# A change to a kernel

A Trainium2 kernel in raw Bass. Each change is traced through the code before it is run; then its result is given, and at the end why.

## The inputs

From the reference program:

~~~python
D_MODEL = 1024
BATCH = 1
SEQ = 1024
DEPTH = 2
GRID_W = 64
CTX_LEN = 256
D_MIX = D_MODEL
HEAD_DIM = 64
A_WIDTH = D_MIX // 2
A_HEADS = A_WIDTH // HEAD_DIM
A_KV_HEADS = A_HEADS // 4
A_GROUP = A_HEADS // A_KV_HEADS
B_WIDTH = D_MIX // 4
B_GROUPS = B_WIDTH // HEAD_DIM
CHUNK = 128
C_WIDTH = D_MIX // 4
C_HEADS = C_WIDTH // HEAD_DIM
C_QK_DIM = HEAD_DIM // 2
D_FF = 256 * ((8 * D_MODEL // 3 + 255) // 256)
CONV_W = 3
Q_BLOCK = 128
ROPE_THETA = 10000.0
EPS = 1e-6
N_MOD = 6
IN_SIZES = (A_WIDTH, A_KV_HEADS * HEAD_DIM, A_KV_HEADS * HEAD_DIM,
            B_WIDTH, B_WIDTH,
            C_WIDTH, C_WIDTH, C_WIDTH)
IN_SPLITS = tuple(int(s) for s in np.cumsum(IN_SIZES)[:-1])
D_IN = int(sum(IN_SIZES))
kernel_name = "hybrid_headgroup_dit_block"
_drawn_inputs = setup_inputs
def setup_inputs(seed: int = 0) -> dict:
    key = jax.random.key(seed)
    ks = jax.random.split(key, 26)
    nrm = lambda k, shp: jax.random.normal(k, shp, jnp.float32)
    L, D = DEPTH, D_MODEL
    return {
        "x": nrm(ks[0], (BATCH, SEQ, D)),
        "c": nrm(ks[1], (BATCH, D)),
        "ctx": nrm(ks[2], (BATCH, CTX_LEN, D)),
        "c_ctx": nrm(ks[3], (D,)),
        "w_mod": nrm(ks[4], (L, D, N_MOD * D)) * (0.5 * D ** -0.5),
        "b_mod": nrm(ks[5], (L, N_MOD * D)) * 0.01,
        "g_pre_mix": 1.0 + 0.02 * nrm(ks[6], (L, D)),
        "g_post_mix": 1.0 + 0.02 * nrm(ks[7], (L, D)),
        "w_in": nrm(ks[8], (L, D, D_IN)) * D ** -0.5,
        "gq_a": 1.0 + 0.02 * nrm(ks[9], (L, HEAD_DIM)),
        "gk_a": 1.0 + 0.02 * nrm(ks[10], (L, HEAD_DIM)),
        "gv_b": 1.0 + 0.02 * nrm(ks[11], (L, B_WIDTH)),
        "w_s": nrm(ks[12], (L, B_GROUPS, CHUNK, CHUNK)) * CHUNK ** -0.5,
        "b_s": nrm(ks[13], (L, B_GROUPS, CHUNK)) * 0.02,
        "lam_q1": nrm(ks[14], (L, C_QK_DIM)) * 0.1,
        "lam_k1": nrm(ks[15], (L, C_QK_DIM)) * 0.1,
        "lam_q2": nrm(ks[16], (L, C_QK_DIM)) * 0.1,
        "lam_k2": nrm(ks[17], (L, C_QK_DIM)) * 0.1,
        "g_sub_c": 1.0 + 0.02 * nrm(ks[18], (L, HEAD_DIM)),
        "w_out": nrm(ks[19], (L, D_MIX, D)) * D_MIX ** -0.5,
        "g_pre_ffn": 1.0 + 0.02 * nrm(ks[20], (L, D)),
        "g_post_ffn": 1.0 + 0.02 * nrm(ks[21], (L, D)),
        "w_up": nrm(ks[22], (L, D, 2 * D_FF)) * D ** -0.5,
        "w_conv": nrm(ks[23], (L, CONV_W, 2 * D_FF)) * CONV_W ** -0.5,
        "b_conv": nrm(ks[24], (L, 2 * D_FF)) * 0.02,
        "w_down": nrm(ks[25], (L, D_FF, D)) * D_FF ** -0.5,
    }
def setup_inputs(seed=0):
    import zlib
    import numpy as np
    out = dict(_drawn_inputs(seed))
    spreads = {}
    factors = {'g_pre_mix': 6.336,
     'g_post_mix': 6.464,
     'gq_a': 8.0,
     'gk_a': 8.0,
     'gv_b': 8.0,
     'b_s': 8.0,
     'lam_q1': 8.0,
     'lam_k1': 6.3,
     'lam_q2': 5.409,
     'lam_k2': 3.505,
     'g_sub_c': 55.915,
     'g_pre_ffn': 5.271,
     'g_post_ffn': 7.007,
     'b_conv': 5.467}
    for name, (base, spread) in spreads.items():
        noise = np.random.default_rng([zlib.crc32(name.encode()), seed]).standard_normal(out[name].shape)
        drawn = base * np.exp(spread * noise) if base else spread * noise
        out[name] = __import__('jax').numpy.asarray(drawn.astype(out[name].dtype))
    for name, factor in factors.items():
        out[name] = (out[name] * factor).astype(out[name].dtype)
    return out
~~~

## The kernel

This version passes the check below. Parts that the changes do not touch are left out, as marked.

~~~python
from contextlib import ExitStack
import numpy as np
import concourse.bass as bass
from concourse import mybir
F32 = mybir.dt.float32
F32R = mybir.dt.float32r
ALU = mybir.AluOpType
ACT = mybir.ActivationFunctionType
AX = mybir.AxisListType.X
P = 128
DEPTH = 2
D = 1024
SEQ = 1024
CTX_LEN = 256
GRID_W = 64
HD = 64
AH = 8
AKV = 2
BW = 256
BG = BW // HD
CH = 4
CD = HD // 2
DFF = 2816
D_IN = 2048
N_MOD = 6
EPS = 1e-6
ROPE_THETA = 10000.0
KD = D // P
CT = CTX_LEN // P
NT = (CTX_LEN + SEQ) // P
NF = DFF // P
# ... lines 32 to 36 left out
KV_N = 768
# ... lines 38 to 44 left out
V_TAP = V_GFFN + KD
V_BCONV = V_TAP + 3 * 2 * NF
# ... lines 47 to 52 left out
    for width, at in ((HD, 0), (CD, HD)):
# ... lines 54 to 62 left out
def skewed(e, n, stages, ahead):
    last = max(lag for lag, _ in stages)
    assert ahead % 2 == 0 and n % 2 == 0 and ahead >= last
    for s in range(ahead):
        for lag, stage in stages:
            if 0 <= s - lag < n:
                stage(s - lag, (s - lag) % 2)
    with e.Fori(0, (n - ahead) // 2) as i:
        for u in range(2):
            for lag, stage in stages:
                stage(i * 2 + (ahead + u - lag), (u - lag) % 2)
    for s in range(n, n + last):
        for lag, stage in stages:
            if 0 <= s - lag < n:
                stage(s - lag, (s - lag) % 2)
def pair(r, u):
    return (r - u) // 2
def first_layer_tile(ctx_v, x_v):
    return lambda t: ctx_v[t] if isinstance(t, int) and t < CT else x_v[t - CT]
# ... lines 82 to 85 left out
class Phase:
# ... lines 87 to 90 left out
    def __exit__(self, *a):
        self.ctx.__exit__(*a)
        if self.sems and a[0] is None:
            self.nc.clear_and_free_semaphores(self.sems)
            self.nc.all_engine_barrier()
    def sb(self, name, shape, dt=F32):
        return self.ctx.enter_context(self.nc.sbuf_tensor(f"{self.name}_{name}", shape, dt))
    def ps(self, name, shape, dt=F32):
        return self.ctx.enter_context(self.nc.psum_tensor(f"{self.name}_{name}", shape, dt))
    def sem(self, name):
# ... lines 101 to 128 stand in the diff
        self.xn = ph.sb("xn", [P, 2, D])
        self.ss, self.ms, self.rs = (ph.sb(f"nt_{n}", [P, 2]) for n in ("ss", "ms", "rs"))
# ... lines 131 to 135 left out
        self.turned = ph.sem("nt_turned")
        self.mod_done = ph.sem("nt_mod_done")
        self.hi_done = ph.sem("nt_hi_done")
        self.lo_done = ph.sem("nt_lo_done")
        self.stored = [ph.sem("hT_stored0"), ph.sem("hT_stored1")]
    def credits(self, e, engine):
        if engine == "tensor":
            e.sem_inc(self.turned, 4)
        if engine == "vector":
            e.sem_inc(self.mod_done, 8)
            e.sem_inc(self.lo_done, 2)
# ... lines 147 to 149 left out
    def scalar_norm(self, e, r, u, x):
        e.wait_ge(self.turned, r * 2 + 2)
# ... lines 152 to 159 left out
    def tensor_turn(self, e, r, u):
        e.wait_ge(self.xn_done, r + 3)
        for k in range(KD):
            if k % 4 == 0:
                e.wait_ge(self.mod_done, r * 8 + k + 4)
            ins = e.transpose(self.tp[:, k, :], self.xn[:, u, k * P:(k + 1) * P], self.c.ident[:, :])
# ... lines 166 to 174 left out
    def scalar_hi(self, e, r, u, q, used=None):
        e.wait_ge(self.mod_done, r * 8 + 16)
        e.wait_ge(self.stored[u], q * 16 + 16)
        if used is not None:
            e.wait_ge(used, r + 1)
        e.copy(self.hs[:, u, 0], self.hf[:, u]).then_inc(self.hi_done, 1)
# ... lines 181 to 191 left out
def modulation_phase(nc, c_in, c_ctx, w_mod, b_mod, mod_d):
    CW, GRP = 512, 4
    NG = N_MOD * D // (CW * GRP)
    RING = 4
    with Phase(nc, "mod") as ph:
# ... lines 197 to 199 left out
        bias = ph.sb("bias", [P, DEPTH * NG, CW])
# ... lines 201 to 256 left out
def setup_phase(nc, l, c, inp, mod_d, ident_in):
    with Phase(nc, f"set{l}") as ph:
# ... lines 259 to 265 left out
        turn = ph.ps("turn", [P, 8, P])
        loaded, turned, vec_done, lam_done, exp_done, zeroed, chain = (
            ph.sem(n) for n in ("loaded", "turned", "vec_done", "lam_done", "exp_done", "zeroed", "chain"))
# ... lines 269 to 274 left out
        pieces = []
        for at, src in sources:
# ... lines 277 to 301 left out
        def _(e):
# ... lines 303 to 305 left out
            for g in range(BG):
                ins = e.transpose(turn[:, 4 + g, :], ws[:, g, :], c.ident[:, :])
# ... lines 308 to 342 left out
def norm_phase(nc, l, c, x_of, hT_d):
    with Phase(nc, f"nm{l}") as ph:
        nt = NormTurn(ph, c, 0, hT_d, 0)
# ... lines 346 to 349 left out
        def _(e):
            nt.credits(e, "sync")
            def load(r, u):
                e.wait_ge(nt.xn_done, r + 1)
                e.dma_start(x[:, u, :], x_of(r)).then_inc(x_in[u], 16)
            load(0, 0)
            load(1, 1)
            with e.Fori(0, NT // 2 - 1) as i:
                for u in range(2):
                    load(i * 2 + (2 + u), u)
                    nt.sync_store(e, i * 2 + u, u)
            for u in range(2):
                nt.sync_store(e, NT - 2 + u, u)
            nt.sync_end(e, NT)
        @block.scalar
        def _(e):
            e.sem_inc(nt.xn_done, 2)
# ... lines 367 to 373 stand in the diff
        @block.tensor
        def _(e):
            nt.credits(e, "tensor")
            skewed(e, NT, [(1, lambda r, u: nt.tensor_turn(e, r, u))], 4)
        @block.vector
        def _(e):
            nt.credits(e, "vector")
            def mod(r, u):
                nt.vector_mod(e, r, u, CTXV if isinstance(r, int) and r < CT else LATV)
                nt.vector_lo(e, r, u)
            skewed(e, NT, [(1, mod)], 4)
def kv_phase(nc, l, c, w_in, hT_d, rope_in):
    with Phase(nc, f"kv{l}") as ph:
        w = SplitLoad(ph, w_in, KV_COLS, KV_N)
        hs = ph.sb("hs", [P, 2, 2, KD, P], F32R)
        rope = ph.sb("rope", [P, NT, 2, HD + CD])
        kv = ph.ps("kv", [P, 2, 1024])
        raw = ph.sb("raw", [P, 2, KV_N])
# ... lines 392 to 404 left out
        turned = ph.sem("k_turned")
# ... lines 406 to 408 left out
        def _(e):
            def load(r, u):
                e.wait_ge(mm_done, r + 1)
                e.dma_start(hs[:, u].bitcast(F32), hT_d[r]).then_inc(h_in[u], 16)
# ... lines 413 to 420 left out
        def _(e):
            e.sem_inc(raw_done, 2)
            e.sem_inc(evac, 2)
            def evacuate(r, u):
                e.wait_ge(mm_done, r + 3)
                e.wait_ge(post, r * POST + POST)
                e.wait_ge(cpost, r * CPOST + CPOST)
                e.copy(raw[:, u, :], kv[:, u, 0:KV_N]).then_inc(raw_done, 1)
# ... lines 429 to 436 left out
        def _(e):
            e.sem_inc(cpost, 2 * CPOST)
            def post_c(r, u):
# ... lines 440 to 443 left out
                kc = raw[:, u, KC0:KC0 + CH * 2 * CD].rearrange("p (s d) -> p s d", d=CD)
                rope_steps(e, cpost, at, kc, kcr[:, u], ca[:, :, :], cb[:, :, :],
                           rope[:, r, 0, HD:], rope[:, r, 1, HD:], 2 * CH, CD)
                e.tensor_copy(c.v[:, r, 0:AKV, :], raw[:, u, VA0:VA0 + AKV * HD].rearrange("p (h d) -> p h d", d=HD)).then_inc(cpost, 1)
                e.tensor_copy(c.v[:, r, AKV:, :], raw[:, u, VC0:VC0 + CH * HD].rearrange("p (h d) -> p h d", d=HD)).then_inc(cpost, 1)
# ... lines 449 to 454 left out
            skewed(e, NT, [(1, stats_k), (1, post_c)], 2)
        @block.tensor
        def _(e):
# ... lines 458 to 469 stand in the diff
            def keys_turn(r, u):
                e.wait_ge(post, r * POST + 3 * POST)
                for g in range(3):
                    e.wait_ge(evac, r * 3 + (g + 1))
                    for j in range(4):
                        ins = e.transpose(tp[:, (u + g) % 2, j, :], st[:, u, 4 * g + j, :].bitcast(F32), c.ident[:, :])
                    ins.then_inc(turned, 1)
            skewed(e, NT, [(2, keys_turn), (0, project)], 2)
        @block.vector
        def _(e):
            e.sem_inc(post, 2 * POST)
            def post_k(r, u):
# ... lines 482 to 484 left out
                ka = raw[:, u, KA0:KA0 + AKV * HD].rearrange("p (h d) -> p h d", d=HD)
                e.tensor_tensor(kn[:, :, :], ka, ka, ALU.mult).then_inc(post, 1)
# ... lines 487 to 489 left out
                e.tensor_tensor(kn[:, :, :], ka, rk[:, :].unsqueeze(2).broadcast_to([P, AKV, HD]), ALU.mult).then_inc(post, 1)
# ... lines 491 to 511 left out
def query_phase(nc, l, c, t0, w_in, hT_d, q_d, y_d, rope_in):
    n = NT - t0
    with Phase(nc, f"qu{l}") as ph:
# ... lines 515 to 519 left out
        raw = ph.sb("raw", [P, 2, AH * HD + 2 * CH * CD])
# ... lines 521 to 534 left out
        turned = ph.sem("q_turned")
# ... lines 536 to 541 left out
        def _(e):
# ... lines 543 to 545 left out
            def load(r, u):
                e.wait_ge(mm_done, r + 1)
                e.dma_start(hs[:, u].bitcast(F32), hT_d[r + t0]).then_inc(h_in[u], 16)
            def store(r, u):
                e.wait_ge(evac, r * 4 + 8)
                b = pair(r, u) + t0 // 2
                e.dma_start(q_d[b, u], qs[:, u, 0:8, :].bitcast(F32)).then_inc(stored[u], 16)
                for pr in range(2):
                    e.dma_start(q_d[b, 2 + pr].rearrange("p (s t) f -> p t s f", t=2)[:, u], qs[:, u, 8 + 4 * pr:12 + 4 * pr, :].bitcast(F32)).then_inc(stored[u], 16)
                e.wait_ge(ob_done, r + 3)
                e.dma_start(y_d[r + t0, :, AH * HD:AH * HD + BW], ob[:, u, :]).then_inc(ob_stored[u], 16)
# ... lines 557 to 570 left out
        def _(e):
            e.sem_inc(ev, 2 * EV)
            e.sem_inc(evac, 4)
            def evacuate(r, u):
                e.wait_ge(mm_done, r + 3)
                e.wait_ge(post, r * POST + POST)
                e.wait_ge(pq, r * PQ + PQ)
                e.wait_ge(ob_done, r + 1)
                e.copy(raw[:, u, 0:512], qp[:, u, QA0:QA0 + 512]).then_inc(ev, 1)
                e.copy(raw[:, u, 512:768], qp[:, u, QC0:QC0 + 256]).then_inc(ev, 1)
                e.activation(gu[:, u, :], qp[:, u, UB0:UB0 + 512], ACT.Gelu_apprx_tanh).then_inc(ev, 1)
                e.wait_ge(ev, r * EV + (2 * EV + 3))
                e.activation(junk[:, :], gu[:, u, BW:], ACT.Square, scale=BW ** -0.5, accum_out=ssv[:, u:u + 1]).then_inc(ev, 1)
# ... lines 584 to 591 left out
        def _(e):
            e.sem_inc(pq, 2 * PQ)
            def post_c(r, u):
# ... lines 595 to 605 left out
                e.tensor_tensor(qc[:, :, :], raw[:, u, 512:768].rearrange("p (s d) -> p s d", d=CD), c.scale_c[:, 0:1].unsqueeze(2).broadcast_to([P, 2 * CH, CD]), ALU.mult).then_inc(pq, 1)
# ... lines 607 to 610 left out
            skewed(e, n, [(2, post_c)], 4)
        @block.tensor
        def _(e):
# ... lines 614 to 625 stand in the diff
            def turn(r, u):
                e.wait_ge(post, r * POST + 3 * POST)
                for g in range(4):
                    if g == 1:
                        e.wait_ge(ob_done, r + 2)
                    else:
                        e.wait_ge(evac, r * 4 + (4 + max(0, g - 1)))
                    for j in range(4):
                        ins = e.transpose(tp[:, (u + g) % 2, j, :], st[:, u, 4 * g + j, :].bitcast(F32), c.ident[:, :])
                    ins.then_inc(turned, 1)
                e.wait_ge(evac, r * 4 + 7)
                for g in range(BG):
                    ins = e.matmul(tp[:, u, g // 2, (g % 2) * HD:(g % 2 + 1) * HD], c.wsT[:, g, :], vn[:, u, g * HD:(g + 1) * HD],
                                   start=True, stop=True)
                ins.then_inc(turned, 1)
            skewed(e, n, [(3, turn), (1, project)], 4)
        @block.vector
        def _(e):
            e.sem_inc(post, 2 * POST)
            e.sem_inc(ob_done, 2)
            def post_q(r, u):
# ... lines 647 to 666 left out
                e.tensor_tensor(stA[:, :, 1], qn[:, :, :], stA[:, :, 0], ALU.subtract).then_inc(post, 1)
# ... lines 668 to 672 left out
                e.tensor_tensor(stC[:, :, :, 1], qcr[:, u].unsqueeze(2).broadcast_to(wide), stC[:, :, :, 0], ALU.subtract).then_inc(post, 1)
                e.scalar_tensor_tensor(out=vn[:, u, :], in0=gu[:, u, BW:], scalar=rv[:, u:u + 1], in1=c.gv[:, :],
                                       op0=ALU.mult, op1=ALU.mult).then_inc(post, 1)
            def gate(r, u):
                e.wait_ge(turned, r * 5 + 15)
                e.wait_ge(ob_stored[u], pair(r, u) * 16 + 16)
                for g in range(BG):
                    ins = e.scalar_tensor_tensor(out=ob[:, u, g * HD:(g + 1) * HD], in0=tp[:, u, g // 2, (g % 2) * HD:(g % 2 + 1) * HD],
                                                 scalar=c.vec[:, V_BS + g:V_BS + g + 1], in1=gu[:, u, g * HD:(g + 1) * HD],
                                                 op0=ALU.add, op1=ALU.mult)
                ins.then_inc(ob_done, 1)
            w.vector(e)
            e.wait_ge(rope_in_s, 16)
            skewed(e, n, [(3, gate), (2, post_q)], 4)
# ... lines 687 to 692 stand in the diff
    with Phase(nc, f"{name}{l}") as ph:
        S = ph.ps("S", [P, 2, 1536])
# ... lines 695 to 711 stand in the diff
        rinv = ph.sb("rinv", [P, 8])
        oT = ph.sb("oT", [P, 4, P])
        yA = ph.sb("yA", [P, 2, AH * HD])
        tmp = ph.sb("tmp", [P, 4, P])
        oc = ph.sb("oc", [P, 4, HD])
# ... lines 717 to 723 stand in the diff
        turned = ph.sem("p_turned")
        ev_dve = ph.sem("ev_dve")
        ev_act = ph.sem("ev_act")
# ... lines 727 to 790 stand in the diff
                if NA:
                    e.wait_ge(ev_act, i * (SLOTS * NA) + (NA * (n + 1) + 2))
                wait_bank(e, i, ("values", unit, 0))
                pv = ring[:, bank["values", unit, 0]]
                for k in range(n_keys):
                    for half in range(2):
                        head = half if unit < 2 else AKV + 2 * (unit - 2) + half
                        ins = e.matmul(pv[64 * half:64 * half + 64, :, :], c.v[:, k, head, :],
                                       pt[:, unit % 2, k, 4 * half:4 * half + 4, :], start=(k == 0), stop=(k == n_keys - 1))
                ins.then_inc(pv_done, 1)
            def turn_out(i, unit):
                e.wait_ge(oT_done, i * UNITS + (unit + 1 + UNITS))
                wait_bank(e, i, ("out", unit, 0))
# ... lines 804 to 835 stand in the diff
                e.wait_ge(unit_sem, at + 1)
                per = 16 if unit < 2 else 32
                e.wait_ge(y_stored[unit], i * per + per)
                o = ring[:, bank["out", unit, 0]].rearrange("p q (h d) -> p q h d", d=HD)
                if unit < 2:
                    e.wait_ge(o_turned, i * UNITS + (unit + 1))
                    e.tensor_tensor(yA[:, unit, :].rearrange("p (h q d) -> p q h d", h=2, d=HD), o,
                                    rinv[:, :].rearrange("p (h q) -> p q h", h=2).unsqueeze(3).broadcast_to([P, 4, 2, HD]),
                                    ALU.mult).then_inc(unit_sem, 1)
                    return
                second = rinv[:, :].rearrange("p (h q) -> p h q", h=2)[:, :, 2:4]
                e.tensor_scalar(second, second, c.minus_lam[:, 0:1], None, ALU.mult).then_inc(unit_sem, 1)
                e.wait_ge(unit_sem, at + 2)
                e.wait_ge(o_turned, i * UNITS + (unit + 1))
                e.tensor_tensor(tmp[:, :, :].rearrange("p q (h d) -> p q h d", d=HD), o,
                                rinv[:, :].rearrange("p (h q) -> p q h", h=2).unsqueeze(3).broadcast_to([P, 4, 2, HD]),
                                ALU.mult).then_inc(unit_sem, 1)
                e.wait_ge(unit_sem, at + 3)
                flat = oc[:, :, :].rearrange("p (t h) d -> p t (h d)", t=2)
                e.tensor_tensor(flat, tmp[:, 0:2, :], tmp[:, 2:4, :], ALU.add).then_inc(unit_sem, 1)
                e.wait_ge(unit_sem, at + 4)
# ... lines 857 to 884 stand in the diff
            e.sem_inc(ev_act, 2)
            e.sem_inc(oT_done, UNITS)
# ... lines 887 to 914 stand in the diff
                at = AH * HD + BW + (unit - 2) * 2 * HD
# ... lines 916 to 933 stand in the diff
    G = ph.sb("G", [P, 2, D])
    g = ph.sb("g_post", [P, D])
# ... lines 936 to 947 left out
def mix_out_phase(nc, l, c, t0, inp, mod_d, y_d, x_of, xs_d, hT_d):
    n = NT - t0
    with Phase(nc, f"mo{l}") as ph:
        w = SplitLoad(ph, inp["w_out"][l], [(0, D, 0)], D)
        G, gates_sync, gates_vector = gates(ph, c, inp, mod_d, l, GATE_MIX, "g_post_mix")
        nt = NormTurn(ph, c, 1, hT_d, t0)
# ... lines 954 to 969 left out
        @block.sync
        def _(e):
# ... lines 972 to 978 stand in the diff
                e.dma_start(x[:, u, :], x_of(r + t0)).then_inc(x_in[u], 16)
            def store(r, u):
                e.wait_ge(post, r * 2 + 6)
# ... lines 982 to 988 stand in the diff
            for u in range(2):
                e.wait_ge(x_stored[u], 16 + 16 * (n // 2))
        @block.scalar
# ... lines 992 to 998 stand in the diff
                    e.copy(ys[:, u, 0, 4 * h:4 * h + 4, :], yT[:, 4 * h:4 * h + 4, :]).then_inc(ys_hi, 1)
            def square(r, u):
                e.wait_ge(mm_done, r + 3)
                e.wait_ge(sq_done, r + 1)
                e.wait_ge(post, r * 2 + 1)
                e.activation(junk[:, :], op[:, u, :], ACT.Square, scale=D ** -0.5, accum_out=ssm[:, u:u + 1]).then_inc(sq_done, 1)
# ... lines 1005 to 1010 stand in the diff
        def _(e):
            def stats(r, u):
# ... lines 1013 to 1016 left out
            skewed(e, n, [(2, stats), (3, lambda r, u: nt.pool_norm(e, r, u))], 6)
        @block.tensor
        def _(e):
            nt.credits(e, "tensor")
            e.sem_inc(y_turned, 4)
            e.sem_inc(mm_done, 2)
            def y_turn(r, u):
                e.wait_ge(y_in[u], pair(r, u) * 16 + 16)
                for h in range(2):
                    e.wait_ge(ys_lo, r * 2 + (h + 1))
                    for k in range(4 * h, 4 * h + 4):
# ... lines 1028 to 1040 stand in the diff
            skewed(e, n, [(4, lambda r, u: nt.tensor_turn(e, r, u)), (0, y_turn), (1, project)], 6)
        @block.vector
        def _(e):
            nt.credits(e, "vector")
            e.sem_inc(ys_lo, 2)
# ... lines 1046 to 1052 stand in the diff
                                    ALU.subtract).then_inc(ys_lo, 1)
            def residual(r, u):
                e.wait_ge(pow_done, r * 2 + 2)
# ... lines 1056 to 1058 left out
                e.wait_ge(post, r * 2 + 5)
                e.wait_ge(x_in[u], pair(r, u) * 16 + 16)
# ... lines 1061 to 1066 stand in the diff
                          (0, y_lo), (2, residual)], 6)
def ffn_phase(nc, l, c, t0, w_up, w_down, hT_d, acc):
    n = NT - t0
# ... lines 1070 to 1072 left out
    UNITS = 2 * n
    TAPS = 2 * len(SEGS)
    CONV = 2 * TAPS
    with Phase(nc, f"ff{l}") as ph:
# ... lines 1077 to 1129 left out
        def _(e):
            e.sem_inc(up_done, 2)
            e.sem_inc(dn_done, UNITS)
            def up(j, first=False):
                for s in range(2):
                    e.wait_ge(u_lo_done, j * 2 + (s + 3))
                    e.wait_ge(conv, j * CONV + (s + 1) * TAPS)
                    for i, (a, b) in enumerate(CHUNKS):
                        if first and s == 0:
                            e.wait_ge(h_in[i], 16 * (b - a) // P)
                        for k in range(KD):
                            ins = product(e, z[s][:, a:b], (u_hi[:, s, k, :], u_lo[:, s, k, :]),
                                          (hT[:, 0, k, a:b], hT[:, 1, k, a:b]), k == 0, k == KD - 1)
                    ins.then_inc(up_done, 1)
            def down(q):
                e.wait_ge(d_lo_done, q * 2 + 3)
                e.wait_ge(a_lo_done, q * 2 + 3)
                for m in range(UNITS):
                    t, half = m // 2, m % 2
                    e.wait_ge(acc_done, q * UNITS + (m + 1))
                    for u in range(2):
                        ins = product(e, dn[:, half, :], (a_hi[:, u, t * P:(t + 1) * P], a_lo[:, u, t * P:(t + 1) * P]),
# ... lines 1152 to 1174 left out
            def step(j, u, q, more):
                for s in range(2):
                    middle(j, s)
                    if more:
                        split_up(j + 1, s)
                e.wait_ge(conv, j * CONV + (CONV + TAPS))
                e.activation(tz[0][:, :], tz[0][:, :], ACT.Silu).then_inc(silu_done, 1)
                e.wait_ge(dn_done, q * UNITS + UNITS)
                e.wait_ge(d_in, j * 16 + 16)
                e.copy(d_hi[:, u], d_raw[:, :]).then_inc(d_hi_done, 1)
                e.wait_ge(gated, j + 1)
                e.copy(a_hi[:, u], tz[0][:, :]).then_inc(a_hi_done, 1)
# ... lines 1187 to 1226 left out
            def step(j, u, q, more):
                for i in range(TAPS):
                    tap(j, 0, i)
                if more:
                    split_up(j + 1, 0)
                m = 0
                sums = UNITS if u == 0 and not (isinstance(q, int) and q == 0) else 0
                for i in range(TAPS + 2):
                    if m < sums:
                        accumulate(q - 1, m)
                        m += 1
                    if i < TAPS:
                        tap(j, 1, i)
                    elif i == TAPS:
                        gate(j)
                    elif more:
                        split_up(j + 1, 1)
                for m in range(m, sums):
                    accumulate(q - 1, m)
                split_down(j, u)
                split_a(j, u)
# ... lines 1248 to 1295 left out
def hybrid_block_kernel(nc, inp, out, probe=None):
    mod_d = nc.dram_tensor("mod_d", (DEPTH, 2, N_MOD * D), F32, kind="Internal").ap()
    xs_d = nc.dram_tensor("xs_d", (NT, P, D), F32, kind="Internal").ap()
    hT_d = nc.dram_tensor("hT_d", (NT, P, 2, KD, P), F32, kind="Internal").ap()
    q_d = nc.dram_tensor("q_d", (NT // 2, 4, P, 8, P), F32, kind="Internal").ap()
# ... lines 1301 to 1307 left out
        c.ident = ph.sb("ident", [P, P])
# ... lines 1309 to 1323 left out
                c.kA = keys.sb("kA", [P, 4, TOK], F32R)
                c.kC = keys.sb("kC", [P, 2 * CH, TOK], F32R)
# ... lines 1326 to 1351 left out
~~~

## The check

Each version is built for the chip and then run in the instruction-level simulator with its race detector on. The run must end, and the outputs must be finite and agree with the reference within bounds. A version can fail by a data race, a semaphore race, a deadlock, NaN or inf, wrong values, a read of memory that it has not written, or a refusal by the build. The simulator fills memory that was never written with NaN and refuses most reads of bytes that still belong to an earlier tile.

## Change 1, to the kernel above

~~~diff
--- before.py
+++ after.py
@@ -101,28 +101,31 @@
         self.sems.append(self.nc.alloc_semaphore(f"{self.name}_{name}"))
         return self.sems[-1]
 class SplitLoad:
+    RING = 4
     def __init__(self, ph, dram, cols, n):
         self.dram, self.cols, self.n = dram.rearrange("(k p) c -> k p c", p=P), cols, n
-        self.raw = ph.sb("w_raw", [P, 2, n])
+        self.raw = ph.sb("w_raw", [P, self.RING, n])
         self.hi, self.lo = ph.sb("w_hi", [P, KD, n], F32R), ph.sb("w_lo", [P, KD, n], F32R)
-        self.loaded = [ph.sem("w_loaded0"), ph.sem("w_loaded1")]
+        self.loaded = [ph.sem(f"w_loaded{i}") for i in range(self.RING)]
         self.hi_done, self.lo_done = ph.sem("w_hi_done"), ph.sem("w_lo_done")
     def sync(self, e):
         for k in range(KD):
-            if k >= 2:
-                e.wait_ge(self.lo_done, k - 1)
+            slot = k % self.RING
+            if k >= self.RING:
+                e.wait_ge(self.lo_done, k - self.RING + 1)
             for a, b, at in self.cols:
-                e.dma_start(self.raw[:, k % 2, at:at + b - a], self.dram[k, :, a:b]).then_inc(self.loaded[k % 2], 16)
+                e.dma_start(self.raw[:, slot, at:at + b - a], self.dram[k, :, a:b]).then_inc(self.loaded[slot], 16)
     def scalar(self, e):
         for k in range(KD):
-            e.wait_ge(self.loaded[k % 2], 16 * len(self.cols) * (k // 2 + 1))
-            e.copy(self.hi[:, k, :], self.raw[:, k % 2, :]).then_inc(self.hi_done, 1)
+            slot = k % self.RING
+            e.wait_ge(self.loaded[slot], 16 * len(self.cols) * (k // self.RING + 1))
+            e.copy(self.hi[:, k, :], self.raw[:, slot, :]).then_inc(self.hi_done, 1)
     def vector(self, e):
         for k in range(KD):
             e.wait_ge(self.hi_done, k + 1)
-            e.tensor_tensor(self.lo[:, k, :], self.raw[:, k % 2, :], self.hi[:, k, :], ALU.subtract).then_inc(self.lo_done, 1)
-    def ready(self, e):
-        e.wait_ge(self.lo_done, KD)
+            e.tensor_tensor(self.lo[:, k, :], self.raw[:, k % self.RING, :], self.hi[:, k, :], ALU.subtract).then_inc(self.lo_done, 1)
+    def ready(self, e, k):
+        e.wait_ge(self.lo_done, k + 1)
 class NormTurn:
     def __init__(self, ph, c, which, hT_d, t0):
         self.c, self.which, self.hT_d, self.t0 = c, which, hT_d, t0
@@ -367,7 +370,7 @@
             def norm(r, u):
                 e.wait_ge(x_in[u], pair(r, u) * 16 + 16)
                 nt.scalar_norm(e, r, u, x[:, u, :])
-            skewed(e, NT, [(1, lambda r, u: nt.scalar_hi(e, r, u, pair(r, u))), (0, norm)], 4)
+            skewed(e, NT, [(0, norm), (1, lambda r, u: nt.scalar_hi(e, r, u, pair(r, u)))], 4)
         @block.gpsimd
         def _(e):
             skewed(e, NT, [(0, lambda r, u: nt.pool_norm(e, r, u))], 4)
@@ -458,12 +461,12 @@
             e.sem_inc(mm_done, 2)
             e.sem_inc(turned, 6)
             def project(r, u):
-                if isinstance(r, int) and r == 0:
-                    w.ready(e)
                 e.wait_ge(h_in[u], pair(r, u) * 16 + 16)
                 e.wait_ge(raw_done, r + 1)
                 for a, b in ((0, 512), (512, KV_N)):
                     for k in range(KD):
+                        if isinstance(r, int) and r == 0 and a == 0:
+                            w.ready(e, k)
                         ins = product(e, kv[:, u, a:b], (hs[:, u, 0, k, :], hs[:, u, 1, k, :]),
                                       (w.hi[:, k, a:b], w.lo[:, k, a:b]), k == 0, k == KD - 1)
                 ins.then_inc(mm_done, 1)
@@ -614,12 +617,12 @@
             e.sem_inc(mm_done, 2)
             e.sem_inc(turned, 10)
             def project(r, u):
-                if isinstance(r, int) and r == 0:
-                    w.ready(e)
                 e.wait_ge(h_in[u], pair(r, u) * 16 + 16)
                 e.wait_ge(ev, r * EV + 3)
                 for a, b in ((0, 512), (512, 1024), (1024, Q_N)):
                     for k in range(KD):
+                        if isinstance(r, int) and r == 0 and a == 0:
+                            w.ready(e, k)
                         ins = product(e, qp[:, u, a:b], (hs[:, u, 0, k, :], hs[:, u, 1, k, :]),
                                       (w.hi[:, k, a:b], w.lo[:, k, a:b]), k == 0, k == KD - 1)
                 ins.then_inc(mm_done, 1)
@@ -687,6 +690,9 @@
 def attention_phase(nc, l, c, name, b0, blocks, n_keys, q_d, y_d):
     NK = n_keys * P
     SLOTS, UNITS = 32, 4
+    TURN, PR = 3, 4
+    VALUES, OUT = TURN, TURN + 1
+    STEPS = SLOTS + OUT + 2
     GROUPS = [(a, min(a + 4, n_keys)) for a in range(0, n_keys, 4)]
     NG = len(GROUPS)
     NA = NG - 1
@@ -695,17 +701,14 @@
         pieces = [(a, min(a + 512, NK)) for a in range(0, NK, 512)]
         ring = ph.ps("ring", [P, 2, 4, P])
         uses = []
-        for n in range(SLOTS + 3):
-            if 2 <= n < SLOTS + 2:
-                uses += [("turn", n - 2, g) for g in range(NG)]
-            if n >= 9 and (n - 9) % 8 == 0:
-                uses.append(("values", (n - 9) // 8, 0))
-            if n >= 10 and (n - 10) % 8 == 0:
-                uses.append(("out", (n - 10) // 8, 0))
+        for n in range(SLOTS):
+            uses += [("turn", (n - TURN) % SLOTS, g) for g in range(NG)]
+            uses += [("values", (n // 8 - 1) % UNITS, 0)] if n % 8 == VALUES else []
+            uses += [("out", (n // 8 - 1) % UNITS, 0)] if n % 8 == OUT else []
         assert len(uses) % 2 == 0
         bank = {use: at % 2 for at, use in enumerate(uses)}
-        qu = ph.sb("qu", [P, UNITS, 8, P], F32R)
-        pr = ph.sb("pr", [P, 2, NK])
+        qu = ph.sb("qu", [P, 2, 8, P], F32R)
+        pr = ph.sb("pr", [P, PR, NK])
         pt = ph.sb("pt", [P, 2, n_keys, 8, P])
         nm = ph.sb("nm", [P, 4])
         rsum = ph.sb("rsum", [P, 2, 8])
@@ -717,7 +720,7 @@
         sq = ph.sb("sq", [P, 4, HD])
         yC = ph.sb("yC", [P, 2, 4, HD])
         ssc, msc, rc = (ph.sb(m, [P, 4]) for m in ("ssc", "msc", "rc"))
-        q_in = [ph.sem(f"q_in{i}") for i in range(UNITS)]
+        q_in = [ph.sem(f"q_in{i}") for i in range(2)]
         qk_done = ph.sem("qk_done")
         max_done = ph.sem("max_done")
         exp_done = ph.sem("exp_done")
@@ -727,64 +730,80 @@
         pv_done = ph.sem("pv_done")
         oT_done = ph.sem("oT_done")
         o_turned = ph.sem("o_turned")
-        PER, OFF = 20, [0, 2, 4, 12]
+        PER, OFFS = 20, [0, 2, 4, 12]
         unit_sem = ph.sem("unit")
         pow_done = ph.sem("pow_done")
         y_stored = [ph.sem(f"y_stored{i}") for i in range(UNITS)]
         block = ph.ctx.enter_context(nc.Block())
         def wait_bank(e, i, use):
-            at = uses.index(use)
-            kind, m, g = uses[at - 2]
-            now = 1 if at >= 2 else 0
+            step_of = {"turn": lambda m: m + TURN, "values": lambda m: 8 * (m + 1) + VALUES, "out": lambda m: 8 * (m + 1) + OUT}
+            at, mine = uses.index(use), step_of[use[0]](use[1])
+            while True:
+                at -= 2
+                kind, m, g = uses[at]
+                now = (mine - step_of[kind](m)) // SLOTS
+                if now < 1 or not isinstance(i, int):
+                    break
             if kind == "turn" and g == 0:
-                e.wait_ge(ev_dve, i * SLOTS + (m + 3))
+                e.wait_ge(ev_dve, i * SLOTS + (now * SLOTS + m + 3))
             elif kind == "turn":
-                e.wait_ge(ev_act, i * (SLOTS * NA) + (NA * m + g + 2))
+                e.wait_ge(ev_act, i * (SLOTS * NA) + (now * SLOTS * NA + NA * m + g + 2))
             elif kind == "values":
-                e.wait_ge(oT_done, i * UNITS + (now * UNITS + m + 1))
+                e.wait_ge(oT_done, i * UNITS + ((now + 1) * UNITS + m + 1))
             else:
-                e.wait_ge(unit_sem, i * PER + (now * PER + OFF[m] + (2 if m < 2 else 3)))
-        def over_blocks(e, body):
+                e.wait_ge(unit_sem, i * PER + ((now + 1) * PER + OFFS[m] + (2 if m < 2 else 3)))
+        def with_blocks(e, body):
             if blocks == 1:
                 body(0)
             else:
                 with e.Fori(0, blocks) as i:
                     body(i)
+        def over_blocks(e, step):
+            for n in range(SLOTS):
+                step(0, n, lambda m: (0, m) if m >= 0 else None)
+            if blocks > 1:
+                with e.Fori(1, blocks) as i:
+                    for n in range(SLOTS):
+                        step(i, n, lambda m: (i, m) if m >= 0 else (i - 1, m + SLOTS))
+            for n in range(SLOTS, STEPS):
+                step(blocks - 1, n, lambda m: (blocks - 1, m) if m < SLOTS else None)
         @block.sync
         def _(e):
             def body(i):
                 for unit in range(UNITS):
                     e.wait_ge(qk_done, i * SLOTS + 8 * (unit + 1))
-                    e.dma_start(qu[:, unit].bitcast(F32), q_d[i + b0, unit]).then_inc(q_in[unit], 16)
-            over_blocks(e, body)
+                    e.dma_start(qu[:, unit % 2].bitcast(F32), q_d[i + b0, unit]).then_inc(q_in[unit % 2], 16)
+            with_blocks(e, body)
         @block.tensor
         def _(e):
-            e.sem_inc(qk_done, SLOTS)
-            e.sem_inc(turned, 2 * NG)
+            e.sem_inc(qk_done, 16)
+            e.sem_inc(turned, PR * NG)
             e.sem_inc(pv_done, 2)
-            def scores(i, n):
+            def scores(i, n, piece):
                 unit, s = n // 8, n % 8
-                if s == 0:
-                    e.wait_ge(q_in[unit], i * 16 + 16)
-                e.wait_ge(exp_done, i * SLOTS + (n + 1))
-                for a, b in pieces:
-                    out = S[:, n % 2, a:b]
-                    q = qu[:, unit, s, :]
-                    if unit < 2:
-                        g = s // 4
-                        e.matmul(out, q, c.kA[:, 2 * g + 1, a:b], start=True, stop=False)
-                        ins = e.matmul(out, q, c.kA[:, 2 * g, a:b], start=False, stop=True)
-                    else:
-                        sub = 4 * (unit - 2) + 2 * (s // 4) + (s % 4) // 2
-                        ins = e.matmul(out, q, c.kC[:, sub, a:b], start=True, stop=True)
-                ins.then_inc(qk_done, 1)
-            def turn(i, n):
+                if piece == 0:
+                    if s == 0:
+                        e.wait_ge(q_in[unit % 2], i * 32 + (16 * (unit // 2) + 16))
+                    e.wait_ge(exp_done, i * SLOTS + (n + 1))
+                a, b = pieces[piece]
+                out = S[:, n % 2, a:b]
+                q = qu[:, unit % 2, s, :]
+                if unit < 2:
+                    g = s // 4
+                    e.matmul(out, q, c.kA[:, 2 * g + 1, a:b], start=True, stop=False)
+                    ins = e.matmul(out, q, c.kA[:, 2 * g, a:b], start=False, stop=True)
+                else:
+                    sub = 4 * (unit - 2) + 2 * (s // 4) + (s % 4) // 2
+                    ins = e.matmul(out, q, c.kC[:, sub, a:b], start=True, stop=True)
+                if piece == len(pieces) - 1:
+                    ins.then_inc(qk_done, 1)
+            def turn(i, n, g):
                 e.wait_ge(exp_done, i * SLOTS + (n + 3))
-                for g, (ka, kb) in enumerate(GROUPS):
-                    wait_bank(e, i, ("turn", n, g))
-                    for k in range(ka, kb):
-                        ins = e.transpose(ring[:, bank["turn", n, g], k - ka, :], pr[:, n % 2, k * P:(k + 1) * P], c.ident[:, :])
-                    ins.then_inc(turned, 1)
+                ka, kb = GROUPS[g]
+                wait_bank(e, i, ("turn", n, g))
+                for k in range(ka, kb):
+                    ins = e.transpose(ring[:, bank["turn", n, g], k - ka, :], pr[:, n % PR, k * P:(k + 1) * P], c.ident[:, :])
+                ins.then_inc(turned, 1)
             def values(i, unit):
                 n = 8 * unit + 7
                 e.wait_ge(ev_dve, i * SLOTS + (n + 3))
@@ -804,32 +823,35 @@
                 for j in range(4):
                     ins = e.transpose(ring[:, bank["out", unit, 0], j, :], oT[:, j, :], c.ident[:, :])
                 ins.then_inc(o_turned, 1)
-            def body(i):
-                for n in range(SLOTS + 3):
-                    if n < SLOTS:
-                        scores(i, n)
-                    if 2 <= n < SLOTS + 2:
-                        turn(i, n - 2)
-                    if n >= 9 and (n - 9) % 8 == 0:
-                        values(i, (n - 9) // 8)
-                    if n >= 10 and (n - 10) % 8 == 0:
-                        turn_out(i, (n - 10) // 8)
-            over_blocks(e, body)
+            def step(i, n, before):
+                done = [] if before(n - TURN) is None else [before(n - TURN) + (g,) for g in range(NG)]
+                for use in done[:1]:
+                    turn(*use)
+                if n < SLOTS:
+                    for piece in range(len(pieces)):
+                        scores(i, n, piece)
+                for use in done[1:]:
+                    turn(*use)
+                if n % 8 == VALUES and before(n - 8):
+                    values(before(n - 8)[0], before(n - 8)[1] // 8)
+                if n % 8 == OUT and before(n - 8):
+                    turn_out(before(n - 8)[0], before(n - 8)[1] // 8)
+            over_blocks(e, step)
         @block.vector
         def _(e):
             e.sem_inc(ev_dve, 2)
             e.sem_inc(unit_sem, PER)
             def maximum(i, n):
-                e.wait_ge(qk_done, i * SLOTS + (SLOTS + n + 1))
+                e.wait_ge(qk_done, i * SLOTS + (16 + n + 1))
                 e.tensor_reduce(nm[:, n % 4:n % 4 + 1], S[:, n % 2, 0:NK], AX, ALU.max, negate=True).then_inc(max_done, 1)
             def evacuate(i, n):
                 if n % 8 == 0:
                     e.wait_ge(pv_done, i * UNITS + (n // 8 + 1))
                 ka, kb = GROUPS[0]
-                e.wait_ge(turned, i * (SLOTS * NG) + (NG * n + 1 + 2 * NG))
+                e.wait_ge(turned, i * (SLOTS * NG) + (NG * n + 1 + PR * NG))
                 e.tensor_copy(pt[:, (n // 8) % 2, ka:kb, n % 8, :], ring[:, bank["turn", n, 0], 0:kb - ka, :]).then_inc(ev_dve, 1)
             def finish(i, unit):
-                at = i * PER + (PER + OFF[unit])
+                at = i * PER + (PER + OFFS[unit])
                 e.wait_ge(exp_done, i * SLOTS + (8 * unit + 10))
                 e.wait_ge(unit_sem, at)
                 e.reciprocal(rinv[:, :], rsum[:, unit % 2, :]).then_inc(unit_sem, 1)
@@ -857,28 +879,31 @@
                 e.tensor_tensor(sq[:, :, :], oc[:, :, :], oc[:, :, :], ALU.mult).then_inc(unit_sem, 1)
                 e.wait_ge(unit_sem, at + 5)
                 e.tensor_reduce(ssc[:, :], sq[:, :, :], AX, ALU.add).then_inc(unit_sem, 1)
+            def finish_norm(i, unit):
+                at = i * PER + (PER + OFFS[unit])
                 e.wait_ge(pow_done, i * 4 + 2 * (unit - 1))
                 e.tensor_tensor(sq[:, :, :], oc[:, :, :], rc[:, :].unsqueeze(2).broadcast_to([P, 4, HD]), ALU.mult).then_inc(unit_sem, 1)
                 e.wait_ge(unit_sem, at + 7)
                 e.tensor_tensor(yC[:, unit - 2], sq[:, :, :], c.gsub[:, :].unsqueeze(1).broadcast_to([P, 4, HD]), ALU.mult).then_inc(unit_sem, 1)
-            def body(i):
-                for n in range(SLOTS + 3):
-                    if 2 <= n < SLOTS + 2:
-                        evacuate(i, n - 2)
-                    if n < SLOTS:
-                        maximum(i, n)
-                    if n >= 10 and (n - 10) % 8 == 0:
-                        finish(i, (n - 10) // 8)
-            over_blocks(e, body)
+            def step(i, n, before):
+                if before(n - TURN):
+                    evacuate(*before(n - TURN))
+                if n < SLOTS:
+                    maximum(i, n)
+                if n % 8 == OUT and before(n - 8):
+                    finish(before(n - 8)[0], before(n - 8)[1] // 8)
+                if n % 8 == OUT + 1 and before(n - 8) and before(n - 8)[1] // 8 >= 2:
+                    finish_norm(before(n - 8)[0], before(n - 8)[1] // 8)
+            over_blocks(e, step)
         @block.gpsimd
         def _(e):
             def body(i):
                 for k, unit in enumerate((2, 3)):
-                    e.wait_ge(unit_sem, i * PER + (PER + OFF[unit] + 6))
+                    e.wait_ge(unit_sem, i * PER + (PER + OFFS[unit] + 6))
                     e.tensor_tensor(msc[:, :], ssc[:, :], c.eps_hd[:, 0:4], ALU.add).then_inc(pow_done, 1)
                     e.wait_ge(pow_done, i * 4 + (2 * k + 1))
                     e.tensor_tensor(rc[:, :], msc[:, :], c.minus_half[:, 0:4], ALU.pow).then_inc(pow_done, 1)
-            over_blocks(e, body)
+            with_blocks(e, body)
         @block.scalar
         def _(e):
             e.sem_inc(exp_done, 2)
@@ -887,28 +912,26 @@
             for unit in range(UNITS):
                 e.sem_inc(y_stored[unit], 16 if unit < 2 else 32)
             def exponentials(i, n):
-                unit, s, u = n // 8, n % 8, n % 2
+                unit, s = n // 8, n % 8
                 e.wait_ge(max_done, i * SLOTS + (n + 1))
                 e.wait_ge(turned, i * (SLOTS * NG) + NG * (n + 1))
                 if s == 0:
                     e.wait_ge(unit_sem, i * PER + [5, 13, 21, 23][unit])
-                e.activation(pr[:, u, :], S[:, u, 0:NK], ACT.Exp, bias=nm[:, n % 4:n % 4 + 1], scale=1.0,
+                e.activation(pr[:, n % PR, :], S[:, n % 2, 0:NK], ACT.Exp, bias=nm[:, n % 4:n % 4 + 1], scale=1.0,
                              accum_out=rsum[:, unit % 2, s:s + 1]).then_inc(exp_done, 1)
-            def evacuate(i, n):
+            def evacuate(i, n, g):
                 if n % 8 == 0:
                     e.wait_ge(pv_done, i * UNITS + (n // 8 + 1))
-                for g, (ka, kb) in enumerate(GROUPS):
-                    if g == 0:
-                        continue
-                    e.wait_ge(turned, i * (SLOTS * NG) + (NG * n + g + 1 + 2 * NG))
-                    e.copy(pt[:, (n // 8) % 2, ka:kb, n % 8, :], ring[:, bank["turn", n, g], 0:kb - ka, :]).then_inc(ev_act, 1)
+                ka, kb = GROUPS[g]
+                e.wait_ge(turned, i * (SLOTS * NG) + (NG * n + g + 1 + PR * NG))
+                e.copy(pt[:, (n // 8) % 2, ka:kb, n % 8, :], ring[:, bank["turn", n, g], 0:kb - ka, :]).then_inc(ev_act, 1)
             def out_T(i, unit):
                 e.wait_ge(pv_done, i * UNITS + (unit + 3))
                 if unit:
                     e.wait_ge(o_turned, i * UNITS + unit)
                 e.copy(oT[:, :, :], ring[:, bank["values", unit, 0]]).then_inc(oT_done, 1)
             def store(i, unit):
-                e.wait_ge(unit_sem, i * PER + (PER + (OFF + [PER])[unit + 1]))
+                e.wait_ge(unit_sem, i * PER + (PER + (OFFS + [PER])[unit + 1]))
                 if unit < 2:
                     e.dma_start(y_d[(i + b0) * 2 + unit, :, 0:AH * HD], yA[:, unit, :]).then_inc(y_stored[unit], 16)
                     return
@@ -916,18 +939,17 @@
                 for t in range(2):
                     e.dma_start(y_d[(i + b0) * 2 + t, :, at:at + 2 * HD],
                                 yC[:, unit - 2, 2 * t:2 * t + 2, :].rearrange("p h d -> p (h d)")).then_inc(y_stored[unit], 16)
-            def body(i):
-                for n in range(SLOTS + 3):
-                    if 2 <= n < SLOTS + 2 and NA:
-                        evacuate(i, n - 2)
-                    if n < SLOTS:
-                        exponentials(i, n)
-                    if n >= 9 and (n - 9) % 8 == 0:
-                        out_T(i, (n - 9) // 8)
-                    if n >= 12 and (n - 12) % 8 == 0:
-                        store(i, (n - 12) // 8)
-                store(i, UNITS - 1)
-            over_blocks(e, body)
+            def step(i, n, before):
+                if before(n - TURN):
+                    for g in range(1, NG):
+                        evacuate(*before(n - TURN), g)
+                if n < SLOTS:
+                    exponentials(i, n)
+                if n % 8 == VALUES and before(n - 8):
+                    out_T(before(n - 8)[0], before(n - 8)[1] // 8)
+                if n % 8 == OUT + 2 and before(n - 8):
+                    store(before(n - 8)[0], before(n - 8)[1] // 8)
+            over_blocks(e, step)
             for unit in range(UNITS):
                 e.wait_ge(y_stored[unit], (16 if unit < 2 else 32) * (1 + blocks))
 def gates(ph, c, inp, mod_d, l, which_gate, g_name):
@@ -972,7 +994,9 @@
             nt.credits(e, "sync")
             for u in range(2):
                 e.sem_inc(x_stored[u], 16)
-            def load(r, u):
+            def load(r, u, first=False):
+                if isinstance(r, int) and r < 2 and not first:
+                    return
                 e.wait_ge(y_turned, r * 2 + 2)
                 e.dma_start(y[:, u, :], y_d[r + t0]).then_inc(y_in[u], 16)
                 e.wait_ge(post, r * 2 + 2)
@@ -982,7 +1006,9 @@
                 e.dma_start(xs_d[r + t0], xnew[:, u, :]).then_inc(x_stored[u], 16)
             def store_h(r, u):
                 nt.sync_store(e, r, u)
+            load(0, 0, True)
             w.sync(e)
+            load(1, 1, True)
             gates_sync(e)
             skewed(e, n, [(4, store), (0, load), (5, store_h)], 6)
             nt.sync_end(e, n)
@@ -992,7 +1018,9 @@
         def _(e):
             e.sem_inc(nt.xn_done, 2)
             e.sem_inc(sq_done, 1)
-            def y_hi(r, u):
+            def y_hi(r, u, first=False):
+                if isinstance(r, int) and r == 0 and not first:
+                    return
                 e.wait_ge(mm_done, r + 1)
                 for h in range(2):
                     e.wait_ge(y_turned, r * 2 + (h + 5))
@@ -1005,6 +1033,7 @@
             def norm(r, u):
                 e.wait_ge(post, r * 2 + 6)
                 nt.scalar_norm(e, r, u, xnew[:, u, :])
+            y_hi(0, 0, True)
             w.scalar(e)
             skewed(e, n, [(4, lambda r, u: nt.scalar_hi(e, r, u, pair(r, u))), (0, y_hi), (2, square), (3, norm)], 6)
         @block.gpsimd
@@ -1028,13 +1057,13 @@
                         ins = e.transpose(yT[:, k, :], y[:, u, k * P:(k + 1) * P], c.ident[:, :])
                     ins.then_inc(y_turned, 1)
             def project(r, u):
-                if isinstance(r, int) and r == 0:
-                    w.ready(e)
                 e.wait_ge(ys_lo, r * 2 + 4)
                 e.wait_ge(post, r * 2 + 1)
                 for half in range(2):
                     a = 512 * half
                     for k in range(KD):
+                        if isinstance(r, int) and r == 0 and a == 0:
+                            w.ready(e, k)
                         ins = product(e, op[:, u, a:a + 512], (ys[:, u, 0, k, :], ys[:, u, 1, k, :]),
                                       (w.hi[:, k, a:a + 512], w.lo[:, k, a:a + 512]), k == 0, k == KD - 1)
                 ins.then_inc(mm_done, 1)
@@ -1046,7 +1075,9 @@
             e.sem_inc(post, 4)
             def stream(r):
                 return CTXV if isinstance(r, int) and r + t0 < CT else LATV
-            def y_lo(r, u):
+            def y_lo(r, u, first=False):
+                if isinstance(r, int) and r == 0 and not first:
+                    return
                 for h in range(2):
                     e.wait_ge(ys_hi, r * 2 + (h + 1))
                     e.tensor_tensor(ys[:, u, 1, 4 * h:4 * h + 4, :], yT[:, 4 * h:4 * h + 4, :], ys[:, u, 0, 4 * h:4 * h + 4, :],
@@ -1061,6 +1092,7 @@
                 e.wait_ge(x_stored[u], pair(r, u) * 16 + 16)
                 e.wait_ge(nt.xn_done, r + 1)
                 e.tensor_tensor(xnew[:, u, :], tn[:, :], x[:, u, :], ALU.add).then_inc(post, 1)
+            y_lo(0, 0, True)
             w.vector(e)
             gates_vector(e)
             skewed(e, n, [(4, lambda r, u: nt.vector_mod(e, r, u, stream(r))), (4, lambda r, u: nt.vector_lo(e, r, u)),
~~~

### Trace

1. The hunks, in order.
   - `SplitLoad`: `w_raw` goes from 2 to 4 slots. `loaded` becomes four semaphores, and `ready` takes a `k`.
   - Norm phase, scalar: `norm` and `scalar_hi` swap places in the list.
   - Key/value, query and mix-out `project`: `w.ready(e, k)` moves inside the k loop.
   - Attention constants: `TURN`=3, `PR`=4, `VALUES`=3, `OUT`=4, `STEPS`=`SLOTS + OUT + 2`. `uses` becomes cyclic, `qu` shrinks to 2 slots, `pr` grows to 4, `q_in` becomes two semaphores.
   - `wait_bank`: walks backwards through `uses`. `over_blocks` carries the pipeline across blocks; `with_blocks` keeps the old form.
   - Attention sync, tensor, vector, gpsimd and scalar: the bodies become `step(i, n, before)`, and the credits on `qk_done` and `turned` change.
   - Mix-out: tile 0 (and tile 1 on sync) is hoisted ahead of the weight load by `first` flags.

2. `SplitLoad`. Could slot 0 be refilled too early? For k=4 the queue waits `lo_done` >= 1, which comes after both readers of k=0, since vector's subtraction waits `hi_done`. For k=7 it waits 4. The wait `16 * len(self.cols) * (k // self.RING + 1)` gives one round for k=0..3 and two for k=4..7. Round two on a slot is issued only after round one was consumed, so no partial increments mix. Closed.

3. `w.ready(e, k)` waits `lo_done` >= k+1. `lo` of k follows `hi` of k through `hi_done`, so both operands are ordered for the matmul. Later column ranges and tiles come after k=7 was waited for in the a==0 pass. r==0 is an int in the unrolled prologue of `skewed` for lag 0 (key/value) and lag 1 (query, mix-out). Closed.

4. Norm swap. `scalar_norm(r)` waits `turned` >= 2r+2; with 4 credits and two increments a tile (the increment lines are left out; the credit of 4 fits two), this asks for tile r-2. `scalar_hi(r-2)` was issued one step before. No cycle shows in the printed lines.

5. Attention space, for n_keys=10: `pr` grows by 2 x 1280 x 4 = 10240 bytes and `qu` shrinks by 2 x 4096 = 8192, a net +2048. `kA` 20480, `kC` 40960, `v` 15360 (taken as six heads of 64 over ten tiles), `pt` 81920, `pr` 20480, `qu` 8192 and the small tiles about 12.5 KB come to about 200 KB in decimal, against the 208 KiB the Trainium skill's SBUF page gives as usable. The constants in `c` are partly unseen, so no finding is drawn here.

6. `qu` with two slots. Unit 2 goes to slot 0 after `qk_done` >= 24; with 16 credits that is eight scores, all of unit 0. Tensor waits `q_in[0]` >= 16*(2//2)+16 = 32 for unit 2. For block 1 unit 0 sync waits 32+8=40, which is 24 scores, all of unit 2. Tensor waits 32+16=48. One load in flight per semaphore. Closed.

7. Ring banks. `uses` has 32*3+8 = 104 entries (40 for NG=1), even, so parity survives wrap. Could the first turn wait for something that never happened? `("turn", 0, 0)` sits in step 3; two entries back is in step 2, turn 31, whose `step_of` is 34, so `now` = (3-34)//32 = -1 and the wait is `ev_dve` >= -32+31+3 = 2, met by the credits. In the tail, `("values", 3, 0)` has `mine`=35; entries of turn 0 (step 3) give `now`=1, and the int test skips them, since those turns do not run. Closed.

8. `pr` and `turned`: credit 4*NG. `exponentials(n)` waits NG*(n+1), so tile n-4, the old holder of slot n%4, has been turned. `turn(n-3)` waits `exp_done` >= n, which with 2 credits means exponential n-3 has ended. `scores(n)` waits >= n+1, that is, exponential n-2, which scalar issues at its step n-2. No cycle.

9. Vector's unit counts: 2, 2, 8, 8, with `finish` at step 12 for unit 0 and `finish_norm` one step later. In the tail, `finish` of unit 3 falls at n=36 (36%8=4, before(28) gives unit 3), and `finish_norm` at n=37 (before(29), unit 3). Both are below `STEPS` = 32+4+2 = 38, so both run.

10. Scalar in the tail. `out_T` of unit 3 is at n=35 and runs. When does `store` run? The line is `if n % 8 == OUT + 2 and before(n - 8)`, so n%8 == 6. Within the first 32 steps: n=6 has before(-2) = None for block 0; n=14 gives before(6), unit 0; n=22 unit 1; n=30 unit 2. Unit 3 needs n=38. The tail is `for n in range(SLOTS, STEPS)`, which is 32..37. n=38 is not reached.

11. Is there another store of the last unit 3? For blocks=4, the loop over 1..3 at n=6 stores (i-1, 30//8=3), thus blocks 0, 1, 2. Block 3's unit 3 is left. The old body ended with `store(i, UNITS - 1)`; that line is removed, and nothing replaces it.

12. What waits for it? After `over_blocks`, scalar runs `e.wait_ge(y_stored[unit], (16 if unit < 2 else 32) * (1 + blocks))`. For unit 3 and blocks=4 the wait is 160. The increments are 32 initial plus two DMAs of 16 for three blocks: 32+96 = 128. For blocks=1 the wait is 64 and only the initial 32 exists. The semaphore is local to the phase and its only printed increments are `store` and the initial `sem_inc`. Scalar cannot pass, so the phase's end and the next phase are never reached.

13. Mix-out, briefly. `load(0, 0, True)` waits `y_turned` >= 2 and `post` >= 2, met by credits of 4 each; `y_hi(0, 0, True)` waits `mm_done` >= 1, met by 2. `y_turn(0)` on tensor precedes `project(0)`. The loop copies of tile 0 return early because r is an int. Nothing further, and this phase comes after the blocked one.

14. Weighing. The missing step n=38 is certain on every schedule and stops the first attention phase that is run: scalar waits for a count that no remaining instruction supplies. No race was found in the printed lines of the earlier phases. The wrong data in `y_d` that would follow is never read, since the run does not get that far. The forecast is a hang.

Verdict before the run: it deadlocks (chance of passing: 3 in 100).

### Result

The version deadlocked.

~~~text
DeadlockException: Deadlock detected!
simulate(): machine quiescent with 5 timeline(s) still parked — deadlock:
  The program has branches, so an instruction said to be still to come may never run.
  Core 0: ACT is stuck at I-4272 (UnconditionalBranch, just after kernel.py:932): ac0_y_stored3 (Sem116) is 32 and must be >= 64. Everything found on this core that adds to it has run; ACT I-4145 (EventSemaphore, just before kernel.py:920) is the last in program order.
  Core 0: DVE is stuck at I-4278 (EventSemaphore, just after kernel.py:887): barrier_Pool_Activation_PE_DVE_SP_release (Sem97) is 0 and must be >= 1. PL I-4283 (EventSemaphore, just before kernel.py:94) would add 4, but comes 1 instruction after I-4282, where PL is stuck; 25 more instructions would add to it.
  Core 0: PL is stuck at I-4282 (EventSemaphore, just before kernel.py:94): barrier_Pool_Activation_PE_DVE_SP_gather (Sem96) is 3 and must be >= 4. ACT I-4273 (Drain) would add 1, but comes 1 instruction after I-4272, where ACT is stuck; 100 more instructions would add to it.
  Core 0: SP is stuck at I-4280 (EventSemaphore, just after kernel.py:775): barrier_Pool_Activation_PE_DVE_SP_release (Sem97) is 0 and must be >= 1. PL I-4283 (EventSemaphore, just before kernel.py:94) would add 4, but comes 1 instruction after I-4282, where PL is stuck; 25 more instructions would add to it.
  ... the rest is left out
~~~

## Trying a fix

Steps 10 to 12 found this. ACT parked with ac0_y_stored3 at 32, needing 64, is the case of one block: unit 3's store needs n = 38, which STEPS leaves out. The DVE, PL and SP lines are the barrier behind ACT; the message is cut.

~~~diff
--- before.py
+++ after.py
@@ -693,5 +693,5 @@
     TURN, PR = 3, 4
     VALUES, OUT = TURN, TURN + 1
-    STEPS = SLOTS + OUT + 2
+    STEPS = SLOTS + OUT + 3
     GROUPS = [(a, min(a + 4, n_keys)) for a in range(0, n_keys, 4)]
     NG = len(GROUPS)
~~~

The tail now runs n = 32 to 38. At 38 only scalar's store matches, adding 32 for unit 3: one block gives 64, four give 160. Its unit_sem count comes from finish_norm at n = 37. Tensor and vector do nothing at 38, and no space changes. Later blocks with carried indices and the hoisted mix-out tile have not run yet; their printed waits balance, but a hidden fault there remains the risk. Chance of passing: 86 in 100.

The patched version passed the check.

The pass confirms the step count, and with it the four-block phases and the hoisted mix-out tile, in the simulator though not on a chip; no hunk was tested alone. The patch cures the fault by issuing the missing stores. It gives up nothing of the change: the added trip matches no tensor or vector stage. A `store(blocks - 1, UNITS - 1)` after scalar's `over_blocks(e, step)` would also do.

## Why change 1 failed

The deciding rule comes from the code's counts and the message: a wait can pass only if the program still holds enough increments for it. Before the change the explicit `store(i, UNITS - 1)` closed each block, whatever the step range. A chip would be stopped as well, since the instructions are absent; the Trainium skill's page on debugging hangs lists unsatisfiable semaphore waits as a cause.

The trace in hindsight. The trace's forecast was right, by the real cause, and steps 10 to 12 decided it.

Step 7 is false at "`ev_dve` >= -32+31+3 = 2"; its "two entries back is in step 2, turn 31" holds for `NG` = 3 but not for `NG` = 1. With `NG` = 3 the entry is turn 31 with g = 1, so the wait is on `ev_act` at -64+62+1+2 = 1. With `NG` = 1 it is turn 30 in step 1, and the wait is on `ev_dve` at -32+30+3 = 1. Either is met by the credits, so the conclusion stands.

Step 1 is false in two places that do not touch the verdict. In mix-out, `load(1, 1, True)` follows `w.sync(e)`, so only tile 0 is hoisted ahead of the weight load. In attention, sync and gpsimd keep `body(i)` under `with_blocks`; only tensor, vector and scalar become `step(i, n, before)`.

Step 4 rested partly on left-out increments and said so; step 5 left the space sum open. The patched version's pass settles both for the simulator and the build only.

To carry over. When a software pipeline is made to run across blocks and an explicit final call is removed, work out the largest step index at which each delayed stage fires for the last unit, and compare it with the exclusive end of the tail's range and with the final semaphore wait.
